# A change to a kernel

A Trainium2 kernel in raw Bass for eight cores. Each change is traced through the code before it is run; then its result is given, and at the end why.

## The inputs

From the reference program:

~~~python
D_MODEL = 2048
BATCH = 8
SEQ = 2048
DEPTH = 1
HEAD_DIM = 64
BLOCK = 128
SWA_WINDOW = 128
SWA_Q_HEADS = (D_MODEL // 2) // HEAD_DIM
SWA_KV_HEADS = max(1, SWA_Q_HEADS // 8)
SWA_GROUP = SWA_Q_HEADS // SWA_KV_HEADS
DIFF_V_DIM = 2 * HEAD_DIM
DIFF_HEADS = (D_MODEL // 2) // DIFF_V_DIM
D_FF = -(-(8 * D_MODEL) // (3 * 256)) * 256
PLE_DIM = 256
EPS = 1e-6
W_SWA_Q = SWA_Q_HEADS * HEAD_DIM
W_SWA_KV = SWA_KV_HEADS * HEAD_DIM
W_DIFF_QK = DIFF_HEADS * 2 * HEAD_DIM
W_DIFF_V = DIFF_HEADS * DIFF_V_DIM
IN_WIDTH = W_SWA_Q + 2 * W_SWA_KV + 2 * W_DIFF_QK + W_DIFF_V
SPLITS = tuple(int(c) for c in np.cumsum([W_SWA_Q, W_SWA_KV, W_SWA_KV, W_DIFF_QK, W_DIFF_QK]))
MIX_WIDTH = W_SWA_Q + W_DIFF_V
kernel_name = "hybrid_swa_sink_diff_attn_block"
def setup_inputs(seed: int = 0) -> dict:
    key = jax.random.key(seed)
    ks = jax.random.split(key, 24)
    f32 = jnp.float32
    def w(k, shape, fan_in):
        return jax.random.normal(k, shape, f32) * (fan_in ** -0.5)
    def gain(k, shape):
        return 1.0 + 0.01 * jax.random.normal(k, shape, f32)
    return {
        "x": jax.random.normal(ks[0], (BATCH, SEQ, D_MODEL), f32),
        "p": jax.random.normal(ks[1], (DEPTH, BATCH, SEQ, PLE_DIM), f32),
        "g_attn": gain(ks[2], (DEPTH, D_MODEL)),
        "w_in": w(ks[3], (DEPTH, D_MODEL, IN_WIDTH), D_MODEL),
        "qn_swa": gain(ks[4], (DEPTH, HEAD_DIM)),
        "kn_swa": gain(ks[5], (DEPTH, HEAD_DIM)),
        "sinks": jax.random.normal(ks[6], (DEPTH, SWA_Q_HEADS), f32),
        "qn_diff": gain(ks[7], (DEPTH, HEAD_DIM)),
        "kn_diff": gain(ks[8], (DEPTH, HEAD_DIM)),
        "lambda_q1": 0.1 * jax.random.normal(ks[9], (DEPTH, HEAD_DIM), f32),
        "lambda_k1": 0.1 * jax.random.normal(ks[10], (DEPTH, HEAD_DIM), f32),
        "lambda_q2": 0.1 * jax.random.normal(ks[11], (DEPTH, HEAD_DIM), f32),
        "lambda_k2": 0.1 * jax.random.normal(ks[12], (DEPTH, HEAD_DIM), f32),
        "g_sub": gain(ks[13], (DEPTH, DIFF_V_DIM)),
        "w_out": w(ks[14], (DEPTH, MIX_WIDTH, D_MODEL), MIX_WIDTH),
        "g_ffn": gain(ks[15], (DEPTH, D_MODEL)),
        "w_gate": w(ks[16], (DEPTH, D_MODEL, D_FF), D_MODEL),
        "w_up": w(ks[17], (DEPTH, D_MODEL, D_FF), D_MODEL),
        "w_down": w(ks[18], (DEPTH, D_FF, D_MODEL), D_FF),
        "g_ple": gain(ks[19], (DEPTH, D_MODEL)),
        "w_ple_gate": w(ks[20], (DEPTH, D_MODEL, D_MODEL), D_MODEL),
        "w_ple_proj": w(ks[21], (DEPTH, PLE_DIM, D_MODEL), PLE_DIM),
        "g_ple_out": gain(ks[22], (DEPTH, D_MODEL)),
    }
~~~

## The kernel

This version passes the check below. Parts that the changes do not touch are left out, as marked.

~~~python
import numpy as np
from contextlib import ExitStack
import concourse.bass as bass
import concourse.mybir as mybir
from concourse.bass_utils import run_bass_kernel_spmd
F32 = mybir.dt.float32
BF16 = mybir.dt.bfloat16
ALU = mybir.AluOpType
AF = mybir.ActivationFunctionType
AX = mybir.AxisListType
S = 2048
D = 2048
HT = S // 2
DFF = 5632
NF = DFF // 128
EPS = 1e-6
NEG = -30000.0
C_GATTN, C_GFFN, C_GPLE, C_GPO = 0, 16, 32, 48
C_QNS, C_KNS, C_QND, C_KND, C_GSUB = 64, 65, 66, 67, 68
C_SINK = 69
C_LQ1, C_LK1, C_LQ2, C_LK2 = 77, 141, 205, 269
C_SROW = 333
C_GSROW = 349
NCST = 480
class Once:
    def __init__(self, eng):
        self.eng = eng
        self.seen = {}
    def wait_ge(self, sem, v):
        if v > self.seen.get(sem.name, 0):
            self.eng.wait_ge(sem, v)
            self.seen[sem.name] = v
class Plan:
    def __init__(self):
        self.steps = []
        self.qk = []
        self.vc = []
        self.clk = 0.0
        self.soon = []
        self.busy = False
        self.ring = 0
        self.fil = []
        self.credit = 0.0
        self.nbank = 0
        self.banks = [7, 3, 4, 5, 6]
        self.nsc = 0
        self.nev = 0
        self.ntp = 0
        self.nod = 0
        self.build()
    def step(self, *s):
        self.steps.append(s)
    def spend(self, ns):
        self.clk += ns
        self.settle()
    def settle(self, force=False):
        if self.busy:
            return
        self.busy = True
        while self.soon:
            i = min(range(len(self.soon)), key=lambda a: self.soon[a][0])
            if self.soon[i][0] > self.clk and not force:
                break
            self.soon.pop(i)[1]()
        self.busy = False
    def later(self, ns, fn):
        self.soon.append((self.clk + ns, fn))
    def rbank(self):
        b = self.ring % 3
        self.ring += 1
        return b
    def pbank(self):
        b = self.banks[self.nbank % len(self.banks)]
        self.nbank += 1
        return b
    def fill(self, ns):
        self.credit += ns
        while self.fil and self.credit > 0:
            t0 = self.clk
            c, fn = self.fil.pop(0)
            fn()
            self.spend(c)
            self.credit -= self.clk - t0
    def fill_all(self):
        self.credit = 0.0
        while self.fil:
            c, fn = self.fil.pop(0)
            fn()
            self.spend(c)
    def fill_cost(self):
        return sum(c for c, _ in self.fil) * 1.1
    def qk_chunk(self, wi, c0, tc, dst):
        me = {}
        wait_ss = 4300 if wi < 8 else 3400
        def mm(k):
            if k == 0:
                me['ch'] = len(self.qk)
                self.qk.append((wi, c0, tc, self.pbank(), dst))
            self.step('mm', me['ch'], k)
            if k == 15:
                self.step('square', me['ch'])
                self.later(800, split)
        def split():
            self.step('split', me['ch'])
            self.later(wait_ss, ss)
        def ss():
            self.step('ss', me['ch'], self.rbank())
            self.clk += 432
            self.later(900, lambda: self.step('fin', me['ch']))
        return [(216, lambda k=k: mm(k)) for k in range(16)]
    def v_chunk(self, wi, c0, ncol, tb0, dst):
        me = {}
        nt = 512 // ncol
        def mm(i, k):
            if i == 0 and k == 0:
                me['vc'] = len(self.vc)
                self.vc.append((wi, c0, ncol, tb0, self.pbank(), dst))
            self.step('vm', me['vc'], i, k)
            if i == nt - 1 and k == 15:
                self.step('vout', me['vc'])
        return [(ncol * 0.43, lambda i=i, k=k: mm(i, k)) for i in range(nt) for k in range(16)]
    def wload(self, wi):
        return [(0, lambda: self.step('wload', wi))] if wi < 17 else []
    def head_qk(self, h, wi):
        out = []
        for tc in range(4):
            out += self.qk_chunk(wi, 0, tc, ('dq', h))
            out += self.qk_chunk(wi, 128, tc, ('dk', h))
        return out + self.wload(wi + 3)
    def pair_v(self, pr, wi, half):
        out = []
        for j in range(half * 4, half * 4 + 4):
            out += self.v_chunk(wi, 0, 256, j * 2, ('dv', pr, j))
        return out + (self.wload(wi + 3) if half == 1 else [])
    def head_zero(self, s, then):
        for i in range(4):
            self.later(300 + 4500 * i, lambda i=i: self.step('zero', s, i))
        self.later(300 + 4500 * 4, then)
    def build(self):
        for pc in range(4):
            self.step('stat', 0, pc)
            if pc == 0:
                self.step('wload', 0)
        self.step('wload', 1)
        self.step('statfin', 0, self.rbank())
        for k in range(16):
            self.step('norm', 0, k)
        self.step('wload', 2)
        for tc in range(4):
            jobs = [self.qk_chunk(0, 0, tc, ('sk', 0)), self.v_chunk(0, 128, 128, tc * 4, ('sv', tc))]
            for qi in range(4):
                jobs.append(self.qk_chunk(1 + qi // 2, (qi % 2) * 128, tc, ('sq', 0, qi)))
            if tc < 3:
                for pc, dl in enumerate((0, 1500, 5000, 8000)):
                    self.later(dl, lambda pc=pc, tc=tc: self.step('stat', tc + 1, pc))
                self.later(11500, lambda tc=tc: self.step('statfin', tc + 1, self.rbank()))
                for k in range(16):
                    self.later(12500 + 600 * k, lambda k=k, tc=tc: self.step('norm', tc + 1, k))
            if tc == 3:
                self.step('table')
            for ji, jb in enumerate(jobs):
                for c, fn in jb:
                    fn()
                    self.spend(c)
                if tc == 3 and ji in (1, 3, 5):
                    self.step('wload', 3 + ji // 2)
        self.nbank = 0
        self.banks = [3, 4, 5]
        for wi in (3, 4):
            for cc in range(2):
                for tc in range(4):
                    self.fil += self.qk_chunk(wi, cc * 128, tc, ('sq', 1, (wi - 3) * 2 + cc))
            self.fil += self.wload(wi + 3)
        self.local_group(0)
        self.step('ones', 0)
        self.head_zero(0, lambda: self.step('aug', 0))
        self.fil += self.pair_v(0, 5, 0) + self.pair_v(0, 5, 1) + self.head_qk(0, 6)
        self.local_group(1)
        vw = {1: 7, 2: 10, 3: 13}
        qw = [5, 8, 9, 11, 12, 14, 15, 16]
        for h in range(7):
            if h == 0:
                self.head_zero(1, lambda: self.step('aug', 1))
            else:
                self.step('aug', h + 1)
            if h < 6:
                pr = h // 2 + 1
                if h % 2 == 0:
                    self.step('ones', pr)
                self.fil += self.pair_v(pr, vw[pr], h % 2)
            self.fil += self.head_qk(h + 1, qw[h + 1])
            if h == 6:
                self.step('gramload')
            self.diff_head(h)
        self.fil += self.gram()
        self.diff_head(7)
        self.ring = 0
        self.tail = len(self.steps)
        self.rbank = lambda: 6
        self.settle(True)
    def local_group(self, g):
        ratio = self.fill_cost() / (31 * 2 * (216 + 112) + 16 * 240)
        q = []
        def front(n, par, kb):
            i = self.nsc
            self.nsc += 1
            self.step('lscore', i, g, n, par, kb, self.rbank())
            self.spend(216)
            self.fill(ratio * 216)
            return i
        def back(n, par, kb, i):
            self.step('lval', i, g, n, par, kb)
            self.spend(112)
            self.fill(ratio * 112)
            if kb == n:
                self.step('lout', i, g, n, par)
                if par == 1:
                    self.later(3000, lambda: tpose(n))
        def tpose(n):
            self.step('ltp', g, n, self.rbank())
            self.clk += 240
        for n in range(16):
            for par in range(2):
                for kb in ((n - 1, n) if n > 0 else (n,)):
                    q.append((n, par, kb, front(n, par, kb)))
                    if len(q) > 3:
                        back(*q.pop(0))
        while q:
            back(*q.pop(0))
        self.fill_all()
    def diff_head(self, h):
        bnd = 1600.0
        attn = 2 * sum((512 - max(0, j - 4 * c) * 128) * 0.84 for c in range(4) for j in range(4 * c + 4))
        ratio = max(0.0, (self.fill_cost() - 8 * bnd) / attn)
        q = []
        def front(c, m, j):
            n = 512 - max(0, j - 4 * c) * 128
            i = self.nsc
            self.nsc += 1
            self.step('score', i, h, c, m, j, self.rbank())
            self.spend(n * 0.42)
            self.fill(ratio * n * 0.42)
            return i
        def back(c, m, j, i):
            if j == 0:
                self.fill(bnd)
            self.step('val', i, h, c, m, j)
            n = 512 - max(0, j - 4 * c) * 128
            self.spend(n * 0.42)
            self.fill(ratio * n * 0.42)
            if j == 4 * c + 3:
                self.step('out', i, h, c, m)
                if m == 1:
                    self.later(4000, lambda: fin1(c))
        def fin1(c):
            self.step('orstd', h, c)
            self.later(1200, lambda: fin2(c))
        def fin2(c):
            self.step('onorm', h, c)
            self.later(3500, lambda: fin3(c))
        def fin3(c):
            self.step('tp', h, c, self.rbank())
            self.clk += 240
        for c in range(4):
            self.step('hook', h, c)
            for m in range(2):
                for j in range(4 * c + 4):
                    q.append((c, m, j, front(c, m, j)))
                    if len(q) > 3:
                        back(*q.pop(0))
        while q:
            back(*q.pop(0))
        self.fill_all()
    def gram(self):
        out = [(4000, lambda: None), (4500, lambda: None)]
        for m in range(2):
            for k in range(16):
                out.append((110, lambda m=m, k=k: self.step('gmm', m, k)))
        out.append((0, lambda: self.step('gout')))
        out.append((1500, lambda: None))
        for tc in range(4):
            for mt in range(2):
                for i in range(4):
                    out.append((216, lambda tc=tc, mt=mt, i=i: self.step('pmm', tc, mt, i)))
                out.append((1500, lambda tc=tc, mt=mt: self.step('pout', tc, mt)))
        return out
def build_nc():
    nc = bass.Bass("TRN2", target_bir_lowering=False)
    dt_in = lambda n, s, d=F32: nc.dram_tensor(n, s, d, kind="ExternalInput").ap()
    xT = dt_in("xT", [D, S])
    pT = dt_in("pT", [256, S])
    w_in = dt_in("w_in", [17, 128, 16, 256])
    w_out = dt_in("w_out", [8, 128, 16, 256])
    w_gate = dt_in("w_gate", [NF // 2, 128, 16, 256])
    w_up = dt_in("w_up", [NF // 2, 128, 16, 256])
    w_down = dt_in("w_down", [16, 128, NF, 128])
    w_pg = dt_in("w_pg", [8, 128, 16, 256])
    w_pp = dt_in("w_pp", [256, D])
    w_ppT = dt_in("w_ppT", [128, 16, 256])
    cstd = dt_in("cst", [128, NCST])
    tb_swa = dt_in("tb_swa", [128, 4096])
    aug = dt_in("aug", [48, S])
    tb_c = dt_in("tb_c", [128, 256])
    outT = nc.dram_tensor("outT", [D, S], F32, kind="ExternalOutput").ap()
    hbuf = nc.dram_tensor("hbuf", [D, S], F32, kind="Internal").ap()
    ybuf = nc.dram_tensor("ybuf", [D, S], BF16, kind="Internal").ap()
    r3buf = nc.dram_tensor("r3buf", [128, S], F32, kind="Internal").ap()
    r1buf = nc.dram_tensor("r1buf", [128, HT], F32, kind="Internal").ap()
    accbuf = nc.dram_tensor("accbuf", [128, HT], F32, kind="Internal").ap()
    vbuf = nc.dram_tensor("vbuf", [D, S], BF16, kind="Internal").ap()
    xv = xT.rearrange("(kc p) s -> p kc s", p=128)
    yv = ybuf.rearrange("(kc p) s -> p kc s", p=128)
    vbv = vbuf.rearrange("(kc p) s -> p kc s", p=128)
    aug_v = aug.rearrange("(h a r) s -> h a r s", h=8, a=2, r=3)
    tbl_v = tb_swa.rearrange("p (a b) -> p a b", a=8, b=512)
    w_pp_v = w_pp.rearrange("(kc p) n -> p kc n", p=128)
    pT_v = pT.rearrange("(kc p) s -> p kc s", p=128)
    plan = Plan()
    front, tail = plan.steps[:plan.tail], plan.steps[plan.tail:]
    QK, VC = plan.qk, plan.vc
    nqk = len(QK)
    ch_of = {(c[4], c[2]): i for i, c in enumerate(QK)}
    vc_of = {c[5]: i for i, c in enumerate(VC)}
    last_of_w = {}
    for st_ in plan.steps:
        if st_[0] == 'mm':
            last_of_w[QK[st_[1]][0]] = ('qk', st_[1])
        if st_[0] == 'vm':
            last_of_w[VC[st_[1]][0]] = ('v', st_[1])
    sc_end = {}
    for st_ in plan.steps:
        if st_[0] == 'score':
            sc_end[st_[2]] = st_[1]
    DVE_CASTS = min(i for i, c in enumerate(QK) if c[0] >= 8)
    ARENA_B = 204 * 1024
    with ExitStack() as st:
        T = lambda name, shape, dt: st.enter_context(nc.sbuf_tensor(name, shape, dt))
        sem = lambda name: st.enter_context(nc.semaphore(name))
        sems = lambda name, n: [sem("%s%d" % (name, i)) for i in range(n)]
        arena = T("arena", [128, ARENA_B // 2], BF16)
        cst = T("cstt", [128, NCST], F32)
        drv = T("drv", [128, 32], F32)
        ones_f = T("ones_f", [128, 128], F32)
        blk_b = T("blk_b", [128, 128], BF16)
        cb = T("cb", [128, 256], BF16)
        est = T("est", [128, 16], F32)
        sm = T("sm", [128, 64], F32)
        psall = st.enter_context(nc.psum_tensor("psall", [128, 4096], F32))
        ps = [psall[:, i * 512:(i + 1) * 512] for i in range(8)]
        psb = [a.bitcast(BF16) for a in ps]
        def at(kb, shape, dt):
            esz = 2 if dt == BF16 else 4
            n = int(np.prod(shape[1:]))
            off = int(kb * 1024)
            assert off + n * esz <= ARENA_B
            v = arena[:, off // 2:(off + n * esz) // 2]
            if dt != BF16:
                v = v.bitcast(dt)
            if len(shape) == 3:
                v = v.rearrange("p (a b) -> p a b", a=shape[1], b=shape[2])
            return v
        xpc = [at(142 + 8 * i, [128, 4, 512], F32) for i in range(6)]
        uT = at(0, [128, 16, S], BF16)
        wB = [at(64 + 8 * i, [128, 16, 256], BF16) for i in range(3)]
        uq = [at(88 + 16 * i, [128, 4, S], BF16) for i in range(2)]
        kg = [[at(120 + 8 * g + 4 * m, [128, S], BF16) for m in range(2)] for g in range(2)]
        vag = [at(136 + 3 * g, [128, 16, 66], BF16) for g in range(2)]
        tbl = at(152, [128, 8, 512], F32)
        yst = [at(168 + 4 * i, [128, 4, 512], BF16) for i in range(2)]
        ebuf = [at(176 + i, [128, 512], BF16) for i in range(6)]
        ta = [at(182 + 2 * i, [128, 512], F32) for i in range(3)]
        yk = [at(188 + i, [128, 512], BF16) for i in range(2)]
        sqn = [at(190 + 2 * i, [128, 512], F32) for i in range(2)]
        hi = [at(194 + i, [128, 512], BF16) for i in range(2)]
        lo = [at(196 + i, [128, 512], BF16) for i in range(2)]
        rt = [at(198 + 2 * i, [128, 512], F32) for i in range(3)]
        dq = [[at(88 + 16 * s_ + 4 * m, [128, S], BF16) for m in range(2)] for s_ in range(2)]
        dk = [[at(96 + 16 * s_ + 4 * m, [128, S], BF16) for m in range(2)] for s_ in range(2)]
        vd = [at(o, [128, 16, 130], BF16) for o in (142, 147, 120, 125)]
        atb = [at(o, [128, 4, 128], F32) for o in (130, 132)]
        od = [at(o, [128, 4, 128], F32) for o in (134, 168)]
        sqd = at(170, [128, 4, 128], F32)
        ytk = [at(o, [128, 4, 128], BF16) for o in (172, 173)]
        ys = [at(o, [128, 512], BF16) for o in (174, 175, 182)]
        acc_e = at(104, [128, 512], F32)
        acc_o = at(106, [128, 512], F32)
        sqx = [at(108 + 2 * i, [128, 512], F32) for i in range(4)]
        rtx = at(116, [128, 512], F32)
        lam_t = at(118, [128, 128], F32)
        pT_g = at(160, [128, 2, S], BF16)
        wpT = at(152, [128, 16, 256], BF16)
        ghi = at(88, [128, 2, 256], BF16)
        glo = at(89, [128, 2, 256], BF16)
        ptmp = at(184, [128, 512], F32)
        pss = [at(144 + 2 * i, [128, 512], F32) for i in range(4)]
        rstd3 = at(174, [128, S], F32)
        yT = at(0, [128, 16, S], BF16)
        wC = [at(64 + 8 * i, [128, 16, 256], BF16) for i in range(2)]
        ht = [at(80, [128, HT], F32), at(84, [128, HT], F32), at(144, [128, HT], F32)]
        xc = [at(o, [128, HT], F32) for o in (136, 140, 186, 190)]
        sqC = at(148, [128, HT], F32)
        rall = at(196, [128, S], F32)
        uF = at(88, [128, 16, HT], BF16)
        uc = [at(8 * i, [128, 8, 512], BF16) for i in range(7)]
        U11, U22, U1, U2, U5, U6, U7 = uc
        aT = at(56, [128, NF, HT], BF16)
        raw = [at(156 + 8 * i, [128, 16, 256], BF16) for i in range(3)]
        ext = [at(144 + 6 * i, [128, 24, 128], BF16) for i in range(2)]
        wd = [at(o, [128, 22, 128], BF16) for o in (144, 172, 150)]
        sil_at = lambda o: [at(o + 2 * i, [128, 512], F32) for i in range(4)]
        upt_at = lambda o: [at(o + 8 + 2 * i, [128, 512], F32) for i in range(2)]
        snap_at = lambda o: [[at(o + 12 + 6 * s_ + 2 * i, [128, 512], F32) for i in range(3)] for s_ in range(2)]
        bufs = [(sil_at(o), upt_at(o), snap_at(o)) for o in (180, 112)]
        hr = [[[at(120 + 8 * s_ + 4 * i, [128, HT], F32) for i in range(2)] for s_ in range(2)],
              [[at(156 + 4 * i, [128, HT], F32) for i in range(2)]] * 2]
        utmp = [[[at(136 + 2 * s_ + i, [128, 512], BF16) for i in range(2)] for s_ in range(2)],
                [[at(164 + 2 * s_ + i, [128, 512], BF16) for i in range(2)] for s_ in range(2)]]
        rs1 = at(168, [128, HT], F32)
        h1 = [at(180 + 4 * i, [128, HT], F32) for i in range(3)]
        us = [at(192 + 2 * i, [128, HT], BF16) for i in range(2)]
        sqE = at(196, [128, HT], F32)
        acc2 = at(200, [128, HT], F32)
        uP = [at(o, [128, 16, HT], BF16) for o in (0, 100)]
        wpp = at(40, [128, 2, D], BF16)
        pTb = at(48, [128, 2, S], BF16)
        wp = [at(o, [128, 16, 256], BF16) for o in (32, 56, 64, 72)]
        r3 = at(156, [128, S], F32)
        r2 = [at(164, [128, HT], F32), acc2]
        h3 = [at(80 + 4 * i, [128, HT], F32) for i in range(5)]
        o3 = [at(o, [128, HT], F32) for o in (132, 136, 140, 184)]
        sg = [at(144 + 2 * i, [128, 512], F32) for i in range(4)]
        tt = [at(172 + 2 * i, [128, 512], F32) for i in range(4)]
        maskb = cb[:, 0:128]
        ident = cb[:, 128:256]
        g_of = {'sk': cst[:, C_KNS:C_KNS + 1], 'sq': drv[:, 0:1], 'dq': drv[:, 1:2], 'dk': cst[:, C_KND:C_KND + 1]}
        gsr = cst[:, C_GSROW:C_GSROW + 128]
        gs_bc = bass.AP(gsr.tensor, gsr.offset, [list(gsr.ap[0]), [0, 4], [1, 128]])
        smc = lambda i: sm[:, i * 4:i * 4 + 4]
        def wide(ap, n):
            return bass.AP(ap.tensor, ap.offset, [list(ap.ap[0]), [1, 4], [0, n]])
        def O_of(h, m):
            b0 = (6, 4)[m] if h == 7 else 6
            return psall[:, b0 * 512:(b0 + 2) * 512].rearrange("p (a b) -> p a b", a=4, b=256), b0
        order = [(nb * 4 + n2, hf) for nb in range(4) for hf in (0, 1) for n2 in range(4)]
        H1C = [6, 5, 5]
        HTC = [11, 11, 10]
        NSTD = 3
        NBLK = NF
        RC = [15, 15, 14]
        WC = [11, 11, 10]
# ... lines 451 to 488 left out
        def tensor(pe):
# ... lines 490 to 493 left out
            def steps(todo):
                nonlocal nst, nev
                for p in todo:
                    kind = p[0]
                    if kind == 'statfin':
# ... lines 499 to 501 left out
                        w.wait_ge(s_acce, tc * 7 + 7)
                        pe.matmul(ps[b], lhsT=ones_f[:], rhs=acc_e, start=True, stop=False)
                        w.wait_ge(s_acco, tc * 7 + 7)
                        pe.matmul(ps[b], lhsT=ones_f[:], rhs=acc_o, start=False, stop=True).then_inc(s_stat, 1)
                        free[b] = (s_xln, tc + 1)
                    elif kind == 'mm':
                        ch, k = p[1], p[2]
                        wi, c0, tc, b, dst = QK[ch]
                        if k == 0:
                            w.wait_ge(*free[b])
                            w.wait_ge(d_wB[wi % 3], 16 * (wi // 3 + 1))
                        w.wait_ge(s_norm, tc * 16 + k + 1)
                        mm = pe.matmul(ps[b], lhsT=wB[wi % 3][:, k, c0:c0 + 128], rhs=uT[:, k, tc * 512:tc * 512 + 512],
                                       start=k == 0, stop=k == 15)
                        if k == 15:
                            mm.then_inc(s_mm, 1)
                            free[b] = (s_fin, ch + 1)
                    elif kind == 'ss':
                        ch, b = p[1], p[2]
                        w.wait_ge(*free[b])
                        w.wait_ge(*lo_done(ch))
                        pe.matmul(ps[b], lhsT=blk_b[:], rhs=hi[ch % 2], start=True, stop=False)
                        pe.matmul(ps[b], lhsT=blk_b[:], rhs=lo[ch % 2], start=False, stop=True).then_inc(s_ss, 1)
                        free[b] = (s_ln, ch + 1)
                    elif kind == 'vm':
                        vc, i, k = p[1], p[2], p[3]
                        wi, c0, ncol, tb0, b, dst = VC[vc]
                        if i == 0 and k == 0:
                            w.wait_ge(*free[b])
# ... lines 531 to 533 left out
                        mm = pe.matmul(ps[b][:, i * ncol:(i + 1) * ncol], lhsT=uT[:, k, t * 128:t * 128 + 128],
                                       rhs=wB[wi % 3][:, k, c0:c0 + ncol], start=k == 0, stop=k == 15)
                        if i == 512 // ncol - 1 and k == 15:
                            mm.then_inc(s_vm, 1)
                            free[b] = (s_vout, vc + 1)
                    elif kind == 'lscore':
# ... lines 540 to 544 left out
                        pe.matmul(ps[b], lhsT=kg[g][par][:, kb * 128:kb * 128 + 128], rhs=uq[g][:, :, n * 128:n * 128 + 128],
                                  start=True, stop=True).then_inc(s_sc, 1)
                        free[b] = (s_add, i + 1)
                    elif kind == 'lval':
# ... lines 549 to 555 left out
                        for q in range(4):
                            mm = pe.matmul(ps[ob][:, q * 128:q * 128 + 65], lhsT=ebuf[i % 6][:, q * 128:q * 128 + 128],
                                           rhs=vag[g][:, kb, 0:65], start=q == 0 and kb == max(n - 1, 0), stop=kb == n,
                                           skip_group_check=True)
                        mm.then_inc(s_val, 1)
                        if kb == n:
# ... lines 562 to 572 left out
                    elif kind == 'score':
                        i, h, c, m, j, b = p[1:]
                        N = 512 - max(0, j - 4 * c) * 128
# ... lines 576 to 579 left out
                        mm = pe.matmul(ps[b][:, 0:N], lhsT=dk[h % 2][m][:, j * 128:j * 128 + 128], rhs=dq[h % 2][m][:, q0:q0 + N],
                                       start=True, stop=j < 4 * c, skip_group_check=True)
                        if j >= 4 * c:
                            w.wait_ge(d_cb, 16)
                            mm = pe.matmul(ps[b][:, 0:128], lhsT=ident, rhs=maskb, start=False, stop=True, skip_group_check=True)
                        mm.then_inc(s_sc, 1)
                        free[b] = (s_exp, i + 1)
                    elif kind == 'val':
# ... lines 588 to 590 left out
                        V = vd[((h // 2) % 2) * 2 + h % 2]
# ... lines 592 to 597 left out
                        for q in range(jk, 4):
                            mm = pe.matmul(O[:, q, 0:129], lhsT=ebuf[i % 6][:, (q - jk) * 128:(q - jk) * 128 + 128],
                                           rhs=V[:, j, 0:129], start=j == 0 and q % 2 == 0, stop=j == 4 * c + q,
                                           skip_group_check=True)
                        mm.then_inc(s_val, 1)
                        if j == 4 * c + 3:
# ... lines 604 to 632 left out
            def oproj(n, pr, k0, k1):
# ... lines 634 to 639 left out
                for k in range(k0, k1):
# ... lines 641 to 645 left out
                    for t in range(2):
                        c0 = (2 * pr + t) * 512
                        mm = pe.matmul(ps[bb[t]], lhsT=wC[n // 2 % 2][:, k, (n % 2) * 128:(n % 2) * 128 + 128],
                                       rhs=yT[:, k, c0:c0 + 512], start=k == 0, stop=k == 15)
                        if k == 15:
                            mm.then_inc(s_op, 1)
# ... lines 652 to 659 left out
            for i in range(4):
                w.wait_ge(*free[4 + i])
                pe.matmul(ps[4 + i], lhsT=ones_f[:], rhs=pss[i], start=True, stop=True).then_inc(s_rm, 1)
                free[4 + i] = (s_rl, i + 1)
            for n in range(1, 16):
                for pr in range(2):
                    oproj(n, pr, 0, 16)
            def settle(b):
                w.wait_ge(*free[b])
            def plain_block(blk):
                w.wait_ge(*raw_ready(0, blk))
                for f2 in range(2):
                    bb = [4 * (blk % 2) + 2 * f2 + t for t in range(2)]
                    settle(bb[0])
                    settle(bb[1])
                    for k in range(16):
                        w.wait_ge(s_u, k + 1)
# ... lines 677 to 682 left out
                    if blk == 0 and f2 == 0:
                        w.wait_ge(s_haccv, 2)
                        for i in range(4):
                            settle(4 + i)
                            pe.matmul(ps[4 + i], lhsT=ones_f[:], rhs=rall[:, i * 512:i * 512 + 512], start=True,
                                      stop=True).then_inc(s_rm, 1)
                            free[4 + i] = (s_rl, i + 5)
            def seven_block(hf, blk):
                sb, gi = sb_of(hf, blk), hf * 22 + blk // 2
                W, E = raw[blk % 3], ext[blk % 2]
                P, Q, X, Y = [4 * (blk % 2) + i for i in range(4)]
                def product(bank, weights, c0, k0, u, first, done):
                    for k in range(8):
                        mm = pe.matmul(ps[bank], lhsT=weights[:, k0 + k, c0:c0 + 128], rhs=u[:, k, :], start=first and k == 0,
                                       stop=done and k == 7, skip_group_check=True)
                    mm.then_inc(s_prod, 1)
                w.wait_ge(s_comb, 2 * sb + 2)
                w.wait_ge(s_uc, 8 * (hf + 1))
                settle(P)
                product(P, W, 128, 0, U11, True, False)
                settle(Q)
                product(Q, W, 0, 8, U22, True, False)
                w.wait_ge(s_snap, 3 * sb + 1)
                product(P, W, 128, 8, U5, False, True)
                w.wait_ge(s_snap, 3 * sb + 2)
                product(Q, W, 0, 0, U2, False, True)
                settle(X)
                product(X, E, 0, 16, U1, True, False)
                settle(Y)
                product(Y, E, 0, 0, U6, True, True)
                w.wait_ge(s_snap, 3 * sb + 3)
                product(X, E, 0, 8, U7, False, True)
                free[P] = (s_w, 2 * sb + 1)
                free[Q] = (s_w, 2 * sb + 2)
                free[Y] = (s_c, 2 * sb + 1)
                free[X] = (s_c, 2 * sb + 2)
            def v_sums(hf, b0):
                for t in range(2):
                    settle(b0 + t)
                    pe.matmul(ps[b0 + t], lhsT=ones_f[:], rhs=r2[hf][:, t * 512:t * 512 + 512], start=True,
                              stop=True).then_inc(s_rm, 1)
                    free[b0 + t] = (s_rl, 2 * hf + t + 9)
            for hf in range(2):
# ... lines 726 to 730 left out
                for n in range(16):
                    di = hf * 16 + n
                    bb = ((0, 1), (2, 3), (4, 5), (6, 7))[n % 4]
                    if hf == 1 and n == 8:
                        w.wait_ge(d_acc, 32)
                        v_sums(0, 4)
                    settle(bb[0])
                    settle(bb[1])
                    for f in range(NF):
                        q = 2 * n + f // 22
# ... lines 741 to 751 left out
            for i, (n, hf) in enumerate(order):
# ... lines 753 to 758 left out
                def gate(k, t):
                    mm = pe.matmul(ps[gb[t]], lhsT=wp[wi % 4][:, k, (n % 2) * 128:(n % 2) * 128 + 128],
                                   rhs=u[:, k, t * 512:t * 512 + 512], start=k == 0, stop=k == 15)
                    if k == 15:
                        mm.then_inc(s_pg, 1)
                        free[gb[t]] = (s_sgs, 2 * i + t + 1)
                def proj():
                    settle(eb[0])
                    settle(eb[1])
                    for t in range(2):
                        for kc in range(2):
                            mm = pe.matmul(ps[eb[t]], lhsT=wpp[:, kc, n * 128:n * 128 + 128],
                                           rhs=pTb[:, kc, hf * HT + t * 512:hf * HT + t * 512 + 512], start=kc == 0, stop=kc == 1)
                        mm.then_inc(s_pp, 1)
                        free[eb[t]] = (s_tt, 2 * i + t + 1)
                if i < 31:
                    settle(gb[0])
                    settle(gb[1])
                    for k in range(16):
                        for t in range(2):
                            gate(k, t)
                    proj()
                else:
                    proj()
                    for t in range(2):
                        settle(gb[t])
                        for k in range(16):
                            gate(k, t)
# ... lines 787 to 789 left out
        def scalar(act):
# ... lines 791 to 794 left out
            def steps(todo):
                for p in todo:
# ... lines 797 to 841 left out
                    elif kind == 'ltp':
# ... lines 843 to 845 left out
                        if n % 4 == 0:
                            w.wait_ge(d_yst[n // 4 % 2], 16 * (g * 2 + n // 8))
                        c0 = (n % 4) * 128
                        act.activation(out=y[:, :, c0:c0 + 128], in_=psb[b][:, 0:512].rearrange("p (a b) -> p a b", a=4, b=128),
                                       func=AF.Copy).then_inc(s_yst, 1)
                    elif kind == 'score':
                        i, h, c, m, j, b = p[1:]
                        N = 512 - max(0, j - 4 * c) * 128
# ... lines 854 to 896 left out
            def copy_of(hf, blk, i, idx):
                sb = sb_of(hf, blk)
                w.wait_ge(s_prod, 7 * sb + idx)
                act.activation(out=set_of(hf, blk)[2][sb % 2][i], in_=ps[4 * (blk % 2) + i], func=AF.Copy).then_inc(s_snap, 1)
            def v_rstd(hf, b0):
                for t in range(2):
                    r = r2[hf][:, t * 512:t * 512 + 512]
                    w.wait_ge(s_rm, 2 * hf + t + 9)
                    act.activation(out=r, in_=ps[b0 + t], func=AF.Ln, scale=1.0 / D, bias=EPS).then_inc(s_rl, 1)
                    w.wait_ge(s_rl, 2 * hf + t + 9)
                    act.activation(out=r, in_=r, func=AF.Exp, scale=-0.5).then_inc(s_rs, 1)
# ... lines 908 to 960 left out
        def vector(dve):
# ... lines 962 to 989 left out
            def steps(todo):
                nonlocal nev, nrec, nsd
                for p in todo:
# ... lines 993 to 1008 left out
                    elif kind == 'split' and p[1] >= DVE_CASTS:
# ... lines 1010 to 1014 left out
                        dve.tensor_tensor(out=lo[ch % 2], in0=sqn[ch % 2], in1=hi[ch % 2], op=ALU.subtract).then_inc(s_lov, 1)
                    elif kind == 'fin':
                        ch = p[1]
                        wi, c0, tc, b, dst = QK[ch]
                        t0, t1 = tc * 512, tc * 512 + 512
                        gc = g_of[dst[0]]
                        w.wait_ge(s_rt, ch + 1)
                        if dst[0] == 'sq':
                            dve.scalar_tensor_tensor(out=uq[dst[1]][:, dst[2], t0:t1], in0=ps[b], scalar=gc, in1=rt[ch % 3],
                                                     op0=ALU.mult, op1=ALU.mult).then_inc(s_fin, 1)
                        else:
                            if dst[0] == 'sk':
                                lo_t, hi_t = kg[0][0], kg[1][1]
                            else:
                                w.wait_ge(s_zero, 1 + 4 * (dst[1] % 2 + 1))
                                lo_t, hi_t = (dq if dst[0] == 'dq' else dk)[dst[1] % 2]
                            dve.scalar_tensor_tensor(out=lo_t[0:64, t0:t1], in0=ps[b][0:64, :], scalar=gc[0:64, :],
                                                     in1=rt[ch % 3][0:64, :], op0=ALU.mult, op1=ALU.mult)
                            dve.scalar_tensor_tensor(out=hi_t[64:128, t0:t1], in0=ps[b][64:128, :], scalar=gc[64:128, :],
                                                     in1=rt[ch % 3][64:128, :], op0=ALU.mult, op1=ALU.mult).then_inc(s_fin, 1)
                    elif kind == 'vout':
                        vc = p[1]
                        wi, c0, ncol, tb0, b, dst = VC[vc]
                        nt = 512 // ncol
                        src = ps[b].rearrange("p (a b) -> p a b", a=nt, b=ncol)
                        w.wait_ge(s_vm, vc + 1)
                        if dst[0] == 'sv':
                            dve.tensor_copy(out=vag[0][:, tb0:tb0 + nt, 0:64], in_=src[:, :, 0:64])
                            dve.tensor_copy(out=vag[1][:, tb0:tb0 + nt, 0:64], in_=src[:, :, 64:128]).then_inc(s_vout, 1)
                        else:
                            v0 = dst[1] % 2 * 2
                            dve.tensor_copy(out=vd[v0][:, tb0:tb0 + nt, 0:128], in_=src[:, :, 0:128])
                            dve.tensor_copy(out=vd[v0 + 1][:, tb0:tb0 + nt, 0:128], in_=src[:, :, 128:256]).then_inc(s_vout, 1)
# ... lines 1048 to 1054 left out
                    elif kind == 'lout':
                        i, g, n, par = p[1:]
                        O = ps[6 + par].rearrange("p (a b) -> p a b", a=4, b=128)
# ... lines 1058 to 1068 left out
                    elif kind == 'out':
                        i, h, c, m = p[1:]
                        o = h * 4 + c
                        O = O_of(h, m)[0]
# ... lines 1073 to 1075 left out
                        w.wait_ge(s_rec, nev + 1)
                        dst = atb[o % 2] if m == 0 else od[o % 2]
                        dve.tensor_tensor(out=dst, in0=O[:, :, 0:128], in1=wide(r4, 128), op=ALU.mult).then_inc(s_oev, 1)
                        nev += 1
                        if m == 1:
                            w.wait_ge(s_oev, nev)
                            dve.scalar_tensor_tensor(out=dst, in0=dst, scalar=drv[:, 3:4], in1=atb[o % 2], op0=ALU.mult,
                                                     op1=ALU.add).then_inc(s_od, 1)
                            w.wait_ge(s_od, o + 1)
                            w.wait_ge(d_yst[0], 64)
                            dve.tensor_tensor(out=sqd, in0=dst, in1=dst, op=ALU.mult).then_inc(s_odq, 1)
                            w.wait_ge(s_odq, o + 1)
                            dve.reduce_sum(out=smc(8 + o % 8), in_=sqd, axis=AX.X).then_inc(s_osum, 1)
# ... lines 1089 to 1137 left out
            def weight_sums(hf, blk):
                sb = sb_of(hf, blk)
                W, E = raw[blk % 3], ext[blk % 2]
# ... lines 1141 to 1175 left out
            def product(blk, gi, c, x, sil_no):
                f, t = 2 * (blk // 2) + c // 2, c % 2
                w.wait_ge(s_sil, 4 * gi + sil_no)
                dve.tensor_tensor(out=aT[:, f, t * 512:t * 512 + 512], in0=x, in1=set_of(gi // 22, blk)[0][c], op=ALU.mult).then_inc(s_a, 1)
            KN = {1: 0, 2: 1, 4: 2, 6: 3, 7: 4, 9: 5, 11: 6, 12: 7}
            KK = {0: (0, 1), 1: (2,), 2: (3, 4), 3: (5,), 4: (6, 7), 5: ()}
            for hf in range(2):
                for blk in range(NBLK):
                    gi, sb, up = hf * 22 + blk // 2, sb_of(hf, blk), blk % 2
                    sl, ut, sn = set_of(hf, blk)
                    B = [ps[4 * up + i] for i in range(4)]
# ... lines 1187 to 1249 left out
            for i, (n, hf) in enumerate(order):
                gb, eb = ((0, 1), (2, 3)) if i % 2 == 0 else ((4, 5), (6, 7))
                def gated(t):
                    v = 2 * i + t
                    w.wait_ge(s_pg, v + 1)
                    w.wait_ge(s_rs, hf * 2 + t + 9)
                    dve.tensor_tensor(out=sg[v % 4], in0=ps[gb[t]], in1=r2[hf][:, t * 512:t * 512 + 512], op=ALU.mult).then_inc(s_sgs, 1)
                def p_term(t):
                    v = 2 * i + t
                    c0 = hf * HT + t * 512
                    w.wait_ge(s_pp, v + 1)
                    w.wait_ge(d_r3, 32)
                    w.wait_ge(s_out, v - 3)
                    dve.scalar_tensor_tensor(out=tt[v % 4], in0=ps[eb[t]], scalar=cst[:, C_GPO + n:C_GPO + n + 1],
                                             in1=r3[:, c0:c0 + 512], op0=ALU.mult, op1=ALU.mult).then_inc(s_tt, 1)
                def times(t):
                    v = 2 * i + t
                    w.wait_ge(s_sig, v + 1)
                    w.wait_ge(s_tt, v + 1)
                    dve.tensor_tensor(out=tt[v % 4], in0=tt[v % 4], in1=sg[v % 4], op=ALU.mult).then_inc(s_tm, 1)
# ... lines 1270 to 1285 left out
        def gpsimd(pool):
# ... lines 1287 to 1291 left out
            def free_w(wi):
                kind, c = last_of_w[wi]
                w.wait_ge(s_mm if kind == 'qk' else s_vm, c + 1)
            def steps(todo):
                nonlocal nz
# ... lines 1297 to 1372 left out
            def load_raw(hf, blk):
                pool.dma_start(out=raw[blk % 3], in_=(w_gate, w_up)[blk % 2][blk // 2]).then_inc(d_raw[blk % 3], 16)
            def load_wd(q):
                pool.dma_start(out=wd[q % 3], in_=w_down[q // 2][:, q % 2 * 22:q % 2 * 22 + 22, :]).then_inc(d_wd[q % 3], 16)
            def block_done(hf, blk):
                if std(hf, blk):
                    w.wait_ge(s_std, 4 * blk + 4)
                else:
                    w.wait_ge(s_prod, 7 * sb_of(hf, blk) + 7)
# ... lines 1382 to 1446 left out
        def sync(sp):
            w = Once(sp)
            def load_x(i):
                tc, pc = i // 4, i % 4
                sp.dma_start(out=xpc[i % 6], in_=xv[:, pc * 4:(pc + 1) * 4, tc * 512:(tc + 1) * 512]).then_inc(d_x[i % 6], 16)
            def load_xc(oi):
                n, pr = oi // 2, oi % 2
                sp.dma_start(out=xc[oi % 4], in_=xT[n * 128:(n + 1) * 128, pr * HT:(pr + 1) * HT]).then_inc(d_xc[oi % 4], 16)
            def load_y(k0, k1):
                sp.dma_start(out=yT[:, k0:k1, :], in_=yv[:, k0:k1, :]).then_inc(d_yT[k0 // 14], 16)
            def steps(todo):
                for p in todo:
                    kind = p[0]
                    if kind == 'norm' and p[2] % 4 == 3:
                        i = p[1] * 4 + p[2] // 4
                        if i + 6 < 16:
                            w.wait_ge(s_norm, 4 * i + 4)
                            load_x(i + 6)
                    elif kind == 'fin' and QK[p[1]][4][0] == 'sk':
                        tc = QK[p[1]][2]
                        t0, t1 = tc * 512, tc * 512 + 512
# ... lines 1468 to 1488 left out
                    elif kind == 'hook' and p[1:] == (7, 0):
                        w.wait_ge(s_mm, nqk)
                        w.wait_ge(s_vm, len(VC))
                        for q in range(2):
                            w.wait_ge(d_yst[q], 64)
# ... lines 1494 to 1521 left out
            def load_hr(hf, kk):
                for i in range(2):
                    k = kk + 8 * i
                    if hf == 0:
                        w.wait_ge(d_ht[2 * k % 3], 16 * (2 * k // 3 + 1))
                    sp.dma_start(out=hr[hf][kk % 2][i], in_=hbuf[k * 128:(k + 1) * 128, hf * HT:(hf + 1) * HT]).then_inc(d_hr[kk % 2], 16)
# ... lines 1528 to 1534 left out
            def load_h3(i):
                n, hf = order[i]
                w.wait_ge(d_h1s[n % 3], 16 * (hf * H1C[n % 3] + n // 3 + 1))
                if hf == 0:
                    w.wait_ge(d_h1s[n % 3], 16 * H1C[n % 3])
                sp.dma_start(out=h3[i % 5], in_=hbuf[n * 128:(n + 1) * 128, hf * HT:(hf + 1) * HT]).then_inc(d_h3[i % 5], 16)
            def load_v(hf, gk):
                for q in range(2):
                    w.wait_ge(d_us[q], 128 * (hf + 1))
                sp.dma_start(out=uP[hf][:, gk * 4:(gk + 1) * 4, :],
                             in_=vbv[:, gk * 4:(gk + 1) * 4, hf * HT:(hf + 1) * HT]).then_inc(d_v, 16)
            for hf in range(2):
                def load_h1(n):
                    sp.dma_start(out=h1[n % 3], in_=hbuf[n * 128:(n + 1) * 128, hf * HT:(hf + 1) * HT]).then_inc(d_h1[n % 3], 16)
# ... lines 1549 to 1612 left out
def _tables():
# ... lines 1614 to 1618 left out
    for kind in range(2):
        dist = (q - k) if kind == 0 else (q - k + 128.0)
        valid = (dist >= 0) & (dist < 128)
        for g in range(2):
            for par in range(2):
                for i in range(4):
                    H = 8 * g + 2 * i + par
# ... lines 1626 to 1637 left out
def _pack_consts(g_attn, g_ffn, g_ple, g_ple_out, qn_swa, kn_swa, qn_diff, kn_diff, g_sub, sinks, lq1, lk1, lq2, lk2):
# ... lines 1639 to 1643 left out
    c[:, C_QNS] = np.tile(qn_swa, 2)
    c[:, C_KNS] = np.tile(kn_swa, 2)
    c[:, C_QND] = np.tile(qn_diff, 2)
    c[:, C_KND] = np.tile(kn_diff, 2)
# ... lines 1648 to 1662 left out
def _blocks(w, nc):
    k, n = w.shape
    return np.ascontiguousarray(w.reshape(k // 128, 128, n // nc, nc).transpose(2, 1, 0, 3))
def _w_in_cols():
    r = lambda a, n: list(range(a, a + n))
    cols = r(1024, 256) + r(0, 1024)
    qk = lambda h: r(1280 + h * 128, 128) + r(2304 + h * 128, 128)
    vv = lambda pr: r(3328 + pr * 256, 256)
    cols += vv(0) + qk(0) + vv(1) + qk(1) + qk(2) + vv(2) + qk(3) + qk(4) + vv(3) + qk(5) + qk(6) + qk(7)
    return np.asarray(cols)
def kernel(x, p, g_attn, w_in, qn_swa, kn_swa, sinks, qn_diff, kn_diff,
# ... lines 1674 to 1690 left out
    for b in range(8):
        m = dict(shared)
        m["xT"] = np.ascontiguousarray(x[b].T)
        m["pT"] = np.ascontiguousarray(p[0, b].T)
        in_maps.append(m)
    nc = build_nc()
    res = run_bass_kernel_spmd(nc, in_maps, core_ids=list(range(8)))
# ... lines 1698 to 1700 left out
~~~

## The check

Each version is built for the chip and then run in the instruction-level simulator with its race detector on. The run must end, and the outputs must be finite and agree with the reference within bounds. A version can fail by a data race, a semaphore race, a deadlock, NaN or inf, wrong values, a read of memory that it has not written, or a refusal by the build. The simulator fills memory that was never written with NaN and refuses most reads of bytes that still belong to an earlier tile.

## Change 1, to the kernel above

~~~diff
--- before.py
+++ after.py
@@ -39,6 +39,8 @@
         self.soon = []
         self.busy = False
         self.ring = 0
+        self.nring = 3
+        self.held = {}
         self.fil = []
         self.credit = 0.0
         self.nbank = 0
@@ -66,12 +68,15 @@
     def later(self, ns, fn):
         self.soon.append((self.clk + ns, fn))
     def rbank(self):
-        b = self.ring % 3
+        b = self.ring % self.nring
         self.ring += 1
         return b
     def pbank(self):
         b = self.banks[self.nbank % len(self.banks)]
         self.nbank += 1
+        while self.held.get(b):
+            self.clk += 300
+            self.settle()
         return b
     def fill(self, ns):
         self.credit += ns
@@ -95,7 +100,10 @@
         def mm(k):
             if k == 0:
                 me['ch'] = len(self.qk)
-                self.qk.append((wi, c0, tc, self.pbank(), dst))
+                me['b'] = self.pbank()
+                me['ch'] = len(self.qk)
+                self.qk.append((wi, c0, tc, me['b'], dst))
+                self.held[me['b']] = True
             self.step('mm', me['ch'], k)
             if k == 15:
                 self.step('square', me['ch'])
@@ -106,7 +114,10 @@
         def ss():
             self.step('ss', me['ch'], self.rbank())
             self.clk += 432
-            self.later(900, lambda: self.step('fin', me['ch']))
+            self.later(900, fin)
+        def fin():
+            self.step('fin', me['ch'])
+            self.held[me['b']] = False
         return [(216, lambda k=k: mm(k)) for k in range(16)]
     def v_chunk(self, wi, c0, ncol, tb0, dst):
         me = {}
@@ -175,6 +186,9 @@
         self.step('ones', 0)
         self.head_zero(0, lambda: self.step('aug', 0))
         self.fil += self.pair_v(0, 5, 0) + self.pair_v(0, 5, 1) + self.head_qk(0, 6)
+        self.settle(True)
+        self.banks = [4, 5]
+        self.ring, self.nring = 0, 4
         self.local_group(1)
         vw = {1: 7, 2: 10, 3: 13}
         qw = [5, 8, 9, 11, 12, 14, 15, 16]
@@ -192,6 +206,7 @@
             if h == 6:
                 self.step('gramload')
             self.diff_head(h)
+        self.ring, self.nring = 0, 3
         self.fil += self.gram()
         self.diff_head(7)
         self.ring = 0
@@ -223,7 +238,7 @@
             for par in range(2):
                 for kb in ((n - 1, n) if n > 0 else (n,)):
                     q.append((n, par, kb, front(n, par, kb)))
-                    if len(q) > 3:
+                    if len(q) > 4:
                         back(*q.pop(0))
         while q:
             back(*q.pop(0))
@@ -266,7 +281,7 @@
             for m in range(2):
                 for j in range(4 * c + 4):
                     q.append((c, m, j, front(c, m, j)))
-                    if len(q) > 3:
+                    if len(q) > 4:
                         back(*q.pop(0))
         while q:
             back(*q.pop(0))
~~~

### Trace

**Step 1. The hunks.**
- `Plan.__init__`: adds `nring = 3` and the dict `held`. Plan state only.
- `rbank`: the ring modulus becomes `self.nring`.
- `pbank`: loops while `held[b]`, adding 300 to `clk` and calling `settle()`.
- `qk_chunk.mm`: sets `held[b] = True` at k == 0. PSUM bank in `QK[ch][3]`.
- `qk_chunk.ss` and the new `fin`: emits step `fin`, then clears `held`.
- `build`, before `local_group(1)`: `settle(True)`, `banks = [4, 5]`, ring of four (banks 0 to 3).
- `build`, before `gram()` and head 7: ring of three again.
- `local_group` and `diff_head`: the look-ahead test changes from `> 3` to `> 4`; touches `ebuf[i % 6]`, ring banks, `s_sc`, `s_exp`, `s_add`, `s_val`.

**Step 2. Can the loop in `pbank` spin for ever at build time?**
`settle` returns at once when `self.busy` is set, so a call of `pbank` from inside a callback would spin. `pbank` is called from `mm` of `qk_chunk` and `v_chunk`. Those run from `fill`, `fill_all` or the job loop of `build`. The callbacks given to `later` are zero, aug, stat, statfin, norm, split, ss, fin, tpose and fin1 to fin3; they call `rbank` and `step`, never `pbank`.
The holder must also already have its chain queued. Jobs are popped in order, so all sixteen `mm` of a chunk precede the next chunk's k == 0. At k == 15 `self.later(800, split)` is queued; split queues ss, and ss queues `fin`, which clears `held`. Each turn adds 300, so after about 800 + 4300 + 900 ns the bank is released. The loop ends.

**Step 3. Does `me['ch']` stay correct?**
It is set before `pbank`, then again after it, just before the append. Nothing run by `settle` appends to `qk`, so both values agree. `v_chunk` takes `me['vc']` before its `pbank`, and no callback appends to `vc`.

**Step 4. Do two projection banks deadlock the tensor queue?**
The first matmul of a chunk does `w.wait_ge(*free[b])`, with `free[b] = (s_fin, ch + 1)` from the previous chunk. That fin needs the `ss` matmuls of the old chunk on the same queue, so `ss` must come earlier in the step list. Take chunk A on 4, B on 5, C on 4. C's `pbank` returns only once A's `fin` step, and hence A's `ss`, is in the list. The order is mm A, mm B, ss A, fin A, mm C, so the wait can be met. A value chunk taking bank 4 goes through the same loop. Its own bank is freed by `vout`, emitted directly after its last `vm`. This closes at the `held` test.

**Step 5. Are fins still emitted in chunk order?**
The thresholds `ch + 1` need it. The only shortening of the delay is 4300 to 3400, at `wi < 8`. Head 0 uses wi 6 and head 1 wi 8, with `pair_v` between them, eight chunks of 32 jobs at 110 ns. The 900 ns difference cannot reorder them. Elsewhere successive chunks are at least 16 × 216 ns apart.

**Step 6. What does `settle(True)` emit early?**
`head_zero(0, ...)` was called just above, so four `zero` steps and `aug` 0 come out now, along with the leftover split, ss and fin of group 0. `dq[0]` and `dk[0]` occupy 88 to 104 KiB, the bytes of `uq[0]`. Could a zero overtake a read of `uq[0]`? Every group 0 `lscore` is already in the list, since `local_group(0)` drained. The wait in the zero branch itself is left out, so how it guards the bytes cannot be read; whatever earlier steps it names are already listed. `fin` of head 0 waits `s_zero >= 1 + 4*(dst[1] % 2 + 1)` = 5, and those zeros now come before all head 0 chunks. The forced events are popped by time, and each link is queued only by the one before it.

**Step 7. Bank 3 moves from projections to the ring.**
Its last user is a group 0 chunk. The forced settle has emitted its fin, so the first ring user of bank 3 waits `(s_fin, ch + 1)` on a fin already listed. Afterwards `free[3]` is `(s_add, i+1)`, `(s_ln, ch+1)` or `(s_exp, i+1)`, each produced by a step at the same place in the list. Readers take the bank from the step tuple, as in `i, h, c, m, j, b = p[1:]`. Banks 4 and 5 are outside `O_of` for heads 0 to 6, which use 6 and 7; local outputs use `ps[6 + par]`. No overlap.

**Step 8. Does the deeper look-ahead outrun `ebuf`?**
First trip: fronts 0 to 4, then back 0. Middle: before front 20, backs up to 15 are listed; then back 16. Scores 16 to 20 are live in slots 4, 5, 0, 1, 2: five of six. The exp of score 20 reuses the slot of score 14, whose `val` precedes front 20 on the tensor queue. The exp's own wait is left out; it can be met if it asks for score 14's val. Last trip: the `while q` loop drains the rest without new fronts.
In group 0 and head 7 the ring has three banks and five scores are outstanding. Score i waits on the add or exp of score i − 3, or of a later score when an ss or transpose is interleaved, or on an interleaved ss or transpose. None of those needs val i − 4, which comes later: exp i − 3 reuses the slot of score i − 9, and even exp i − 1 that of score i − 7, whose vals are listed. `ta` has three slots, and slot i needs exp i − 3, an earlier step. No cycle.

**Step 9. Output buffers.**
`out` still follows the last `val` of its pass in list order. `od[o % 2]` is rewritten two passes on. The tightest case is chunk 3 of one head to chunk 1 of the next: at least about 7.7 µs of modelled attention against 4000 + 1200 until `onorm` is emitted. One more score of look-ahead does not shrink that, and spinning brings callbacks earlier relative to later work.

**Step 10. Return to three banks before head 7.**
There is no settle here. Pending ss and `tp` callbacks use the later ring 0 to 2, each guarded by `free`. Head 7's second map uses banks 4 and 5, whose last chunks may have pending fins; their callbacks are due within about 5 µs, while head 7 chunk 0 reaches m = 1 after its first map. Would the m = 1 `val` come before them? Head 6's `fill_all` finishes the matmuls, and head 7's first `back` of each pass adds a 1600 ns fill, and `gram` starts with 4000 and 4500 ns items which `spend` adds to `clk`, so the fins come out early. The wait line in `val` is left out. `gmm` carries no bank, so its bank is hidden. If it is bank 3, the last user is now a head 6 score or transpose, recorded in `free[3]`; whether `gmm` waits on `free` is in left-out lines and is not guessed at.

**Step 11. Weighing.**
No new operand, buffer or semaphore appears, and every printed wait can be met by an earlier step. The riskiest new access is the ring's write of bank 3, closed by `w.wait_ge(*free[b])` for `ss` and by the forced settle that lists the bank's last fin first. The remaining doubt is the hidden wait of `gmm` and of head 7's `val`, a race or deadlock only if they rest on hard-coded counts. The forecast is a pass.

Verdict before the run: it passes the check (chance of passing: 80 in 100).

### Result

The version passed the check. It also gave the right result on a Trainium2 chip.

## Why change 1 passed

A near version deadlocked:

~~~text
DeadlockException: Deadlock detected!
simulate(): machine quiescent with 5 timeline(s) still parked — deadlock:
  Core 0: DVE waits for PE, PE waits for DVE.
  Core 0: DVE is stuck at I-24864 (EventSemaphore, just before kernel.py:1056): s_sc (Sem191) is 1 and must be >= 2. PE I-806 (Matmult, kernel.py:548) would add 1, but comes 6 instructions after I-800, where PE is stuck; 762 more instructions would add to it.
  Core 0: PE is stuck at I-800 (EventSemaphore, just before kernel.py:517): s_fin (Sem188) is 18 and must be >= 19. DVE I-24869 (TensorScalarPtr, kernel.py:1026) would add 1, but comes 5 instructions after I-24864, where DVE is stuck; 81 more instructions would add to it.
[cut]
~~~

From that version to this one:

~~~diff
--- before.py
+++ after.py
@@ -41,4 +41,5 @@
         self.ring = 0
         self.nring = 3
+        self.held = {}
         self.fil = []
         self.credit = 0.0
@@ -74,4 +75,7 @@
         b = self.banks[self.nbank % len(self.banks)]
         self.nbank += 1
+        while self.held.get(b):
+            self.clk += 300
+            self.settle()
         return b
     def fill(self, ns):
@@ -97,5 +101,8 @@
             if k == 0:
                 me['ch'] = len(self.qk)
-                self.qk.append((wi, c0, tc, self.pbank(), dst))
+                me['b'] = self.pbank()
+                me['ch'] = len(self.qk)
+                self.qk.append((wi, c0, tc, me['b'], dst))
+                self.held[me['b']] = True
             self.step('mm', me['ch'], k)
             if k == 15:
@@ -108,5 +115,8 @@
             self.step('ss', me['ch'], self.rbank())
             self.clk += 432
-            self.later(900, lambda: self.step('fin', me['ch']))
+            self.later(900, fin)
+        def fin():
+            self.step('fin', me['ch'])
+            self.held[me['b']] = False
         return [(216, lambda k=k: mm(k)) for k in range(16)]
     def v_chunk(self, wi, c0, ncol, tb0, dst):
@@ -167,6 +177,5 @@
                     self.step('wload', 3 + ji // 2)
         self.nbank = 0
-        self.banks = [4, 5]
-        self.ring, self.nring = 0, 4
+        self.banks = [3, 4, 5]
         for wi in (3, 4):
             for cc in range(2):
@@ -178,4 +187,7 @@
         self.head_zero(0, lambda: self.step('aug', 0))
         self.fil += self.pair_v(0, 5, 0) + self.pair_v(0, 5, 1) + self.head_qk(0, 6)
+        self.settle(True)
+        self.banks = [4, 5]
+        self.ring, self.nring = 0, 4
         self.local_group(1)
         vw = {1: 7, 2: 10, 3: 13}
~~~

The weak place is handing a projection bank to a new chunk before the old chunk's `fin` is in the step list. By the printed code, each engine walks that list in order. The first `mm` waits on `free[b] = (s_fin, ch + 1)`, so the old chunk's `ss`, which that `fin` needs, must be listed first.

The near version set `banks = [4, 5]` before group 0, with `nbank = 0`. Chunk 18 was the 23rd bank draw, and 22 % 5 = 2 gave it bank 4. The first filler chunk took bank 4 again. Chunk 18's `fin` comes about 6000 ns after its last matmul (800 + 4300 + 900), while chunk 19 fills only 16 × 216 = 3456 ns.

The message fits. PE sits at I-800 with `s_fin` 18, needing 19. DVE sits earlier at I-24864, with `s_sc` 1, needing 2. The increment that each engine owes the other lies behind its own stuck wait: I-806 on PE, I-24869 on DVE.

Here `while self.held.get(b)` advances `clk` and settles until `fin` is emitted and `held` cleared. Group 0 also keeps `[3, 4, 5]`, and `settle(True)` lists pending fins before bank 3 joins the ring. The passing kernel had no `held`; its three banks started at bank 3, last used by chunk 17, which left time for the fins. Each guard alone: not run.

The trace in hindsight. The forecast was right, and step 4 decided it: the next chunk's matmul waits on an old fin, and the `held` loop lists that fin first. Step 7 closed bank 3 with the forced settle.

Step 5 is false at "eight chunks of 32 jobs". Only `pair_v(1, 7, 0)` lies between `head_qk(0, 6)` and `head_qk(1, 8)`, and one half is four chunks. Four chunks of 32 jobs at about 110 ns still far exceed 900 ns. Two smaller slips change nothing: step 7's list of what `free[3]` can hold leaves out the transposes `ltp` and `tp`, which also draw their bank from `self.rbank()`, and in step 9 `od[o % 2]`, with `o = h * 4 + c`, is rewritten two chunks on, not two passes.

Steps 6, 8 and 10 rested partly on left-out waits: the zero branch, the exp, `val` and `gmm`. The simulator pass settles these for that check, and the right result on a chip agrees.

To carry over. When a change cuts the number of PSUM banks in a planned rotation, find the step that frees each reused bank and check that it is listed before the new matmul's wait, starting with the first draw after the switch.
